# A change to a kernel

A Trainium2 kernel in Tile for eight cores. Each change is traced through the code before it is run; then its result is given, and at the end why.

## The inputs

From the reference program:

~~~python
D_MODEL = 1024
BATCH = 1
SEQ = 1024
DEPTH = 1
GRID_W = 64
CTX_LEN = 256
N_MIXERS = 2
N_HY_LAYERS = (DEPTH + N_MIXERS - 1) // N_MIXERS
N_ML_LAYERS = DEPTH // N_MIXERS
EPS = 1e-6
SHORT_W = 3
HY_EMB_BANDS = 16
HY_EMB_DIM = 1 + 2 * HY_EMB_BANDS
HY_FILTER_WIDTH = 64
HY_MAX_DECAY = math.log(1e-2) / 0.3
HY_MIN_DECAY = math.log(1e-2) / 1.5
ML_INNER = 2 * D_MODEL
ML_HEADS = 4
ML_HEAD_DIM = ML_INNER // ML_HEADS
ML_QKV_BLOCK = 4
ML_N_BLOCKS = ML_INNER // ML_QKV_BLOCK
ML_CHUNK = 128
ML_NORM_EPS = 1e-5
FFN_HIDDEN = 2816
kernel_name = 'hyena_mlstm_prefix_dit'
~~~

## The kernel

This version passes the check below.

~~~python
import math
import ml_dtypes
import numpy as np
import concourse.bass as bass
from concourse import mybir
BF = mybir.dt.bfloat16
F32 = mybir.dt.float32
ACT = mybir.ActivationFunctionType
ALU = mybir.AluOpType
G8 = [list(range(8))]
S8 = ("core_a", "core_b", "hbm")
CB = [(0, 128), (128, 128), (256, 96)]
H = math.sqrt(0.5)
EPS = 1e-6
SYNC = mybir.DependencyInfo(mybir.DependencyClass.Sync, mybir.DependencyReason.DATA)
def input_shard_spec():
    return {
        "x": (None, S8, None),
        "c": (None, S8),
        "mod_w": (None, S8, None),
        "hy_bias": (None, S8),
        "ffn_conv_w": (None, None, None, S8),
        "ffn_conv_b": (None, S8),
    }
def _bf(a):
    return np.ascontiguousarray(np.asarray(a, dtype=np.float32).astype(ml_dtypes.bfloat16))
def _dft_tables():
    j = np.arange(256)
    p = np.arange(128)
    ks = [8 * p, 4 + 8 * p] + [k1 + 8 * (p + 128 * hb) for k1 in (1, 2, 3) for hb in range(2)]
    ks = np.stack(ks)
    th = 2 * np.pi * ((j[:, None, None] * ks[None]) % 2048) / 2048
    c, s = np.cos(th), np.sin(th)
    s[:, 0, 0] = (-1.0) ** j
    w = np.full((8, 128), 2 / 2048.0)
    w[0, 0] = 1 / 2048.0
    ic = np.transpose(c, (1, 2, 0)) * w[:, :, None]
    isn = np.transpose(s, (1, 2, 0)) * w[:, :, None]
    tf = np.stack([c, s], axis=1).reshape(2, 128, 2, 8, 128).transpose(1, 0, 2, 3, 4)
    ti = np.stack([isn, ic], axis=2).transpose(1, 0, 2, 3)
    return _bf(tf), _bf(ti)
def _pos():
    L = 1024
    t = np.linspace(0.0, 1.0, L, dtype=np.float32)[:, None]
    w = (2.0 * math.pi * np.arange(L, dtype=np.float32)[:, None] / L).astype(np.float32)
    bands = np.linspace(1e-4, 15, 16, dtype=np.float32)[None, :]
    pos = np.concatenate([t, np.cos(bands * w), -np.sin(bands * w)], axis=-1).astype(np.float32)
    mx, mn = math.log(1e-2) / 0.3, math.log(1e-2) / 1.5
    deltas = np.linspace(mn, mx, 1024, dtype=np.float32)
    dec = np.exp(-t * np.abs(deltas)[None, :])
    dec = dec.reshape(8, 128, 8, 128).transpose(2, 1, 0, 3)
    return np.ascontiguousarray(pos.T.reshape(33, 8, 128).transpose(1, 0, 2)), _bf(dec)
def kernel(tc, ins, outs):
    nc = tc.nc
    ins = {k: v[:] for k, v in ins.items()}
    tf_np, ti_np = _dft_tables()
    pos_np, dec_np = _pos()
    eye = np.eye(128, dtype=np.float32)
    eyes_np = _bf(np.stack([eye, -eye, H * eye, -H * eye], axis=1))
    tf_d = nc.inline_tensor(tf_np, name="c_tf")
    ti_d = nc.inline_tensor(ti_np, name="c_ti")
    tin_d = nc.inline_tensor(np.ascontiguousarray(-ti_np[:, 2:8, 0, :]), name="c_tin")
    tfn_d = nc.inline_tensor(np.ascontiguousarray(-tf_np[:, :, 1, 2:8, :]), name="c_tfn")
    pos_d = nc.inline_tensor(pos_np, name="c_pos")
    dec_d = nc.inline_tensor(dec_np, name="c_dec")
    eyes_d = nc.inline_tensor(eyes_np, name="c_eyes")
    from contextlib import ExitStack
    with ExitStack() as es:
        P = es.enter_context(tc.sbuf_pool(name="main", bufs=1))
        PS = es.enter_context(tc.psum_pool(name="ps", bufs=1))
        def sb(shape, dt, name, tag=None):
            return P.tile(shape, dt, name=name, tag=tag or name)
        def psb(name="mm", bufs=7):
            return PS.tile([128, 512], F32, name=name, tag=name, bufs=bufs)
        def pst():
            return PS.tile([128, 512], BF, name="tr", tag="mm", bufs=7)
        def after(inst, earlier):
            tc.add_manual_dep(inst.ins, earlier.ins.name, SYNC, reason="load order")
        bulk = []
        def ld(out, in_, dep=None, dist=3):
            i = nc.sync.dma_start(out=out, in_=in_)
            if len(bulk) >= dist:
                after(i, bulk[-dist])
            if dep is not None:
                after(i, dep)
            bulk.append(i)
            return i
        crow = sb([1, 128], BF, "crow")
        nc.sync.dma_start(out=crow[:], in_=ins["c"])
        eyes = sb([128, 4, 128], BF, "eyes")
        nc.sync.dma_start(out=eyes[:, 0, :], in_=eyes_d[:, 0, :])
        ident, nident, hident, nhident = (eyes[:, i, :] for i in range(4))
        xo = sb([128, 1024], BF, "xo")
        nc.sync.dma_start(out=xo[:], in_=ins["x"][0])
        mw1 = sb([128, 16, 128], BF, "mw1")
        nc.sync.dma_start(out=mw1[:], in_=ins["mod_w"][0][:, 0:2048].rearrange("p (j n) -> p j n", n=128))
        rt = sb([128, 128], BF, "rt")
        nc.vector.memset(rt[:], 0.0)
        def row(r0, ap, eng=None):
            (eng or nc.gpsimd).dma_start(out=rt[r0:r0 + ap.shape[0], 0:ap.shape[1]], in_=ap)
        fr4 = sb([4, 64], BF, "fr4")
        for i, n in enumerate(("hy_f_b1", "hy_f_b2", "hy_f_b3", "hy_freq")):
            nc.gpsimd.dma_start(out=fr4[i:i + 1, :], in_=ins[n])
        fw1b = sb([33, 64], BF, "fw1b")
        nc.sync.dma_start(out=fw1b[:], in_=ins["hy_f_w1"][0])
        fw23b = sb([64, 2, 64], BF, "fw23b")
        nc.sync.dma_start(out=fw23b[:, 0, :], in_=ins["hy_f_w2"][0])
        nc.sync.dma_start(out=fw23b[:, 1, :], in_=ins["hy_f_w3"][0])
        pid = nc.sync.partition_id()
        def own(n):
            return bass.ds(pid * n, n)
        post = sb([33, 128], F32, "post")
        nc.sync.dma_start(out=post[:], in_=pos_d[:, :, :][bass.ds(pid, 1)].rearrange("o a b -> (o a) b"))
        win = sb([128, 8, 3, 128], BF, "win")
        winv = ins["hy_w_in"][0].rearrange("(k p) (s n) -> p k s n", p=128, s=3)
        def ld_win(s, dep=None):
            ld(win[:, :, s, :], winv[:, :, s, own(128)], dep=dep)
        ld_win(1)
        ld_win(2)
        rtb = sb([16, 128], BF, "rtb")
        nc.vector.memset(rtb[:], 0.0)
        rt2 = sb([48, 128], BF, "rt2")
        nc.vector.memset(rt2[:], 0.0)
        def rowd(r0, n, ap):
            nc.sync.dma_start(out=rtb[r0:r0 + n, :], in_=ap)
        rowd(0, 3, ins["hy_b_in"][0].rearrange("(k n) -> k n", k=3)[:, own(128)])
        rowd(3, 9, ins["hy_sc_w"][0].rearrange("s (k n) -> (s k) n", k=3)[:, own(128)])
        nc.sync.dma_start(out=rtb[15:16, :], in_=ins["hy_bias"])
        rowd(12, 3, ins["hy_sc_b"][0].rearrange("(k n) -> k n", k=3)[:, own(128)])
        row(8, ins["norm_g"].rearrange("o i (k p) -> (o i k) p", p=128))
        row(32, ins["mod_b"].rearrange("o (k p) -> (o k) p", p=128))
        dmy = sb([128, 4], F32, "dmy")
        nc.vector.memset(dmy[:], 1.0)
        epsc = sb([128, 1], F32, "epsc")
        nc.vector.memset(epsc[:], EPS)
        def warm(func, src):
            nc.scalar.activation(dmy[0:1, 1:2], src, func, scale=0.0, bias=dmy[0:1, 0:1])
        warm(ACT.Silu, dmy[0:1, 0:1])
        ones = sb([128, 128], BF, "ones")
        nc.vector.memset(ones[:], 1.0)
        negh = sb([128, 1], F32, "negh")
        nc.vector.memset(negh[:], -0.5)
        srow = sb([1, 128], BF, "srow")
        nc.scalar.activation(srow[:], crow[:], ACT.Silu)
        pt0 = psb()
        nc.tensor.matmul(pt0[:, 0:1], srow[:], ones[0:1, 0:1], start=True, stop=True)
        scT = sb([128, 1], BF, "scT")
        nc.vector.tensor_copy(scT[:], pt0[:, 0:1])
        def rsqrt(out, in_):
            nc.vector.tensor_scalar(out, in_, 1.0 / 1024, EPS, ALU.mult, ALU.add)
            nc.gpsimd.tensor_tensor(out, out, negh[:], ALU.pow)
        ss = sb([128, 2], F32, "ss")
        rst = sb([128, 1], F32, "rst")
        junk = sb([128, 2, 1024], BF, "junk")
        nc.scalar.activation(junk[:, 0, 0:512], xo[:, 0:512], ACT.Square, accum_out=ss[:, 0:1])
        nc.vector.scalar_tensor_tensor(out=junk[:, 1, 0:512], in0=xo[:, 512:1024], scalar=1.0, in1=xo[:, 512:1024], op0=ALU.mult, op1=ALU.mult, accum_out=ss[:, 1:2])
        nc.vector.tensor_tensor(rst[:], ss[:, 0:1], ss[:, 1:2], ALU.add)
        rsqrt(rst[:], rst[:])
        dgx = sb([128, 128], BF, "dgx")
        nc.vector.tensor_scalar(dgx[:], ident, rst[:], None, ALU.mult)
        uo = sb([128, 8, 128], BF, "uo")
        for h in range(2):
            ps = psb()
            for d in range(4):
                dd = 4 * h + d
                nc.tensor.matmul(ps[:, d * 128:(d + 1) * 128], xo[:, dd * 128:(dd + 1) * 128], dgx[:], start=True, stop=True)
            o = uo[:, 4 * h:4 * h + 4].rearrange("p d t -> p (d t)")
            if h == 0:
                nc.vector.tensor_copy(o, ps[:])
            else:
                ulast = nc.scalar.copy(o, ps[:])
        ug = [sb([128, 8, 4, 128], BF, f"ug{i}", f"xs{i}") for i in range(2)]
        m1g = sb([128, 8, 16], F32, "m1g")
        h3g = sb([64, 8, 128], BF, "h3g")
        ccm = tc.collective(replica_groups=G8, shared_outs=[t[:] for t in ug] + [m1g[:], h3g[:]], sems=4)
        cc = ccm.__enter__()
        def spin(n):
            ps = psb()
            for _ in range(n):
                nc.tensor.matmul(ps[:], ones[:], xo[:, 0:512], start=True, stop=True)
        pf = pst()
        nc.tensor.transpose(pf[0:64, 0:4], fr4[:], ident[0:4, 0:4])
        fp = sb([64, 4], F32, "fp")
        nc.vector.tensor_copy(fp[:], pf[0:64, 0:4])
        frs = sb([64, 4], F32, "frs")
        nc.vector.tensor_scalar(frs[:, 3:4], fp[:, 3:4], 1.0 / (2 * math.pi), None, ALU.mult)
        nc.vector.tensor_scalar(frs[:, 0:3], fp[:, 0:3], frs[:, 3:4], None, ALU.mult)
        fw1 = sb([33, 64], F32, "fw1")
        nc.vector.tensor_copy(fw1[:], fw1b[:])
        fw23 = sb([64, 2, 64], F32, "fw23")
        nc.vector.tensor_copy(fw23[:], fw23b[:])
        MAGIC = 12582912.0
        def mlp(l, hin):
            ps = psb()
            w = fw1[:] if l == 0 else fw23[:, l - 1, :]
            nc.tensor.matmul(ps[0:64, 0:128], w, hin[:], start=True, stop=True)
            u = sb([64, 128], F32, f"fu{l}")
            nc.vector.tensor_scalar(u[:], ps[0:64, 0:128], frs[:, 3:4], frs[:, l:l + 1], ALU.mult, ALU.add)
            rr = sb([64, 128], F32, f"frr{l}")
            nc.vector.tensor_scalar(rr[:], u[:], MAGIC, MAGIC, ALU.add, ALU.subtract)
            nc.vector.tensor_tensor(u[:], u[:], rr[:], ALU.subtract)
            hcur = sb([64, 128], F32 if l < 2 else BF, f"fh{l}")
            nc.scalar.activation(hcur[:], u[:], ACT.Sin, scale=6.283185)
            spin(4 if l else 3)
            return hcur
        pm1 = psb()
        for j in range(16):
            nc.tensor.matmul(pm1[:, j:j + 1], mw1[:, j, :], scT[:], start=True, stop=True)
        m1s = sb([128, 16], F32, "m1s")
        nc.vector.tensor_copy(m1s[:], pm1[:, 0:16])
        pta = sb([128, 80], F32, "pta")
        ptr0 = pst()
        nc.tensor.transpose(ptr0[:, 0:80], rt[0:80, :], ident[0:80, 0:80])
        nc.vector.tensor_copy(pta[:], ptr0[:, 0:80])
        hcur = mlp(0, post)
        cc.remote_dma_broadcast_einops(m1g[:], m1s[:], remote_sem=cc.sems[2], repeat="R p f -> S p R f")
        for i in range(2):
            cc.remote_dma_broadcast_einops(ug[i][:].rearrange("p r d t -> p r (d t)"), uo[:, 4 * i:4 * i + 4].rearrange("p d t -> p (d t)"), remote_sem=cc.sems[i], repeat="R p f -> S p R f")
        wo = sb([64, 2, 128], BF, "wo")
        ld(wo[:], ins["hy_f_wout"][0].rearrange("a (s n) -> a s n", s=2)[:, :, own(128)])
        dec = sb([128, 8, 128], BF, "dec")
        ld(dec[:], dec_d[:, :, :, :][bass.ds(pid, 1)].rearrange("o a b c -> (o a) b c"))
        ld_win(0)
        ld(eyes[:, 1:4, :], eyes_d[:, 1:4, :])
        tf = sb([128, 2, 2, 8, 128], BF, "tf")
        for jb in range(2):
            ld(tf[:, jb], tf_d[:, jb])
        tfn = sb([128, 2, 6, 128], BF, "tfn")
        ld(tfn[:], tfn_d[:, :, :, :])
        mw2 = [sb([128, 16, 128], BF, f"mw2{i}") for i in range(2)]
        for i in range(2):
            ld(mw2[i][:], ins["mod_w"][0][:, 2048 + 2048 * i:4096 + 2048 * i].rearrange("p (j n) -> p j n", n=128))
        ti = sb([128, 8, 2, 256], BF, "ti")
        ld(ti[:, 0:4], ti_d[:, 0:4])
        ld(ti[:, 4:8], ti_d[:, 4:8])
        tin = sb([128, 6, 256], BF, "tin")
        ld(tin[:], tin_d[:, :, :])
        wout = sb([128, 8, 1024], BF, "wout")
        wov = ins["hy_w_out"][0].rearrange("(k p) n -> p k n", p=128)
        for i in range(4):
            ld(wout[:, 2 * i:2 * i + 2], wov[:, 2 * i:2 * i + 2])
        wup = sb([128, 8, 2, 352], BF, "wup")
        wupv = ins["ffn_w_up"][0].rearrange("(k p) (s n) -> p k s n", p=128, s=2)
        for s in (1, 0):
            for kk in range(2):
                ld(wup[:, 4 * kk:4 * kk + 4, s, :], wupv[:, 4 * kk:4 * kk + 4, s, own(352)])
        fgbc = sb([128, 1024], BF, "fgbc")
        ld(fgbc[:], ins["final_g"].unsqueeze(0).broadcast_to([128, 1024]))
        cw = ins["ffn_conv_w"][0].rearrange("a b c -> (a b) c")
        for i, (c0, cn) in enumerate(CB):
            ld(rt2[9 * i:9 * i + 9, 0:cn], cw[:, c0:c0 + cn])
            ld(rt2[27 + i:28 + i, 0:cn], ins["ffn_conv_b"][:, c0:c0 + cn])
        ld(rt2[32:40, :], ins["hy_b_out"].rearrange("o (k p) -> (o k) p", p=128))
        wdn = []
        wdv = ins["ffn_w_down"][0].rearrange("(r n) d -> n r d", n=352)
        def load_wdn(i, tag, dep=None):
            c0, cn = CB[i]
            t = sb([128, 8, 1024], BF, f"wdn{i}", tag)
            for hh in range(4):
                ld(t[0:cn, 2 * hh:2 * hh + 2, :], wdv[c0:c0 + cn, 2 * hh:2 * hh + 2, :], dep=dep if hh == 0 else None)
            wdn.append(t)
        load_wdn(0, "wdn0")
        load_wdn(1, "wdn1")
        for i, t in ((2, m1g), (0, ug[0]), (1, ug[1])):
            cc.wait_inc(cc.sems[i], 16, acquire=[t[:]])
        hcur = mlp(1, hcur)
        mod1 = sb([128, 16], F32, "mod1")
        nc.vector.tensor_reduce(mod1[:], m1g[:].rearrange("p r j -> p j r"), mybir.AxisListType.X, ALU.add)
        nc.vector.tensor_tensor(mod1[:], mod1[:], pta[:, 32:48], ALU.add)
        A1 = sb([128, 8], F32, "A1")
        a1i = nc.vector.scalar_tensor_tensor(out=A1[:], in0=mod1[:, 8:16], scalar=1.0, in1=pta[:, 8:16], op0=ALU.add, op1=ALU.mult)
        sh1b = sb([128, 8], BF, "sh1b")
        nc.vector.tensor_copy(sh1b[:], mod1[:, 0:8])
        bin_ = sb([128, 3], F32, "bin")
        def fold(s):
            pb = psb()
            for k in range(8):
                nc.tensor.matmul(pb[:, 0:1], win[:, k, s, :], sh1b[:, k:k + 1], start=(k == 0), stop=(k == 7))
            nc.vector.tensor_tensor(bin_[:, s:s + 1], pb[:, 0:1], ptb[:, s:s + 1], ALU.add)
            for k in range(8):
                w = win[:, k, s, :]
                (nc.vector if s else nc.gpsimd).tensor_scalar(w, w, A1[:, k:k + 1], None, ALU.mult)
        ptb = sb([128, 16], F32, "ptb")
        ptr1 = pst()
        nc.tensor.transpose(ptr1[:, 0:16], rtb[:], ident[0:16, 0:16])
        nc.vector.tensor_copy(ptb[:], ptr1[:, 0:16])
        fold(1)
        hcur = mlp(2, hcur)
        cc.remote_dma_broadcast_einops(h3g[:], hcur[:], remote_sem=cc.sems[3], repeat="R p f -> S p R f")
        cc.wait_inc(cc.sems[3], 16, acquire=[h3g[:]])
        ccm.__exit__(None, None, None)
        dsc = sb([128, 9, 128], BF, "dsc")
        for i in range(9):
            after(nc.vector.tensor_scalar(dsc[:, i], ident, ptb[:, 3 + i:4 + i], None, ALU.mult), a1i)
        pp = sb([128, 3, 1026], BF, "pp")
        nc.gpsimd.memset(pp[:, :, 0:1], 0.0)
        nc.gpsimd.memset(pp[:, :, 1025:1026], 0.0)
        x0c = sb([128, 1024], BF, "x0c")
        x1c = sb([128, 1024], BF, "x1c")
        z = sb([128, 1024], BF, "z")
        def proj(s, ps, kk, qs=(0, 1), dep=None):
            for q in qs:
                for k in range(4 * kk, 4 * kk + 4):
                    i = nc.tensor.matmul(ps[q][:], win[:, k, s, :], ug[kk][:, 4 * q:4 * q + 4, k % 4, :], start=(k == 0), stop=(k == 7))
                    if dep is not None:
                        after(i, dep)
                if kk == 1:
                    nc.scalar.activation(pp[:, s, 1 + q * 512:1 + (q + 1) * 512], ps[q][:], ACT.Identity, bias=bin_[:, s:s + 1])
            return i
        def sconv(s):
            for q in range(2):
                ps = psb()
                for tap in range(3):
                    nc.tensor.matmul(ps[:], dsc[:, tap * 3 + s], pp[:, s, q * 512 + tap:q * 512 + tap + 512], start=(tap == 0), stop=(tap == 2))
                sl = slice(q * 512, (q + 1) * 512)
                if s == 2:
                    nc.vector.scalar_tensor_tensor(out=z[:, sl], in0=ps[:], scalar=ptb[:, 12 + s:13 + s], in1=x1c[:, sl], op0=ALU.add, op1=ALU.mult)
                else:
                    if s == 1:
                        nc.scalar.activation(x1c[:, sl], ps[:], ACT.Identity, bias=ptb[:, 13:14])
                    else:
                        nc.scalar.activation(x0c[:, sl], ps[:], ACT.Identity, bias=rinv[:, 1:2], scale=rinv[:, 0:1])
        pj = {s: [psb(), psb()] for s in (1, 2)}
        proj(1, pj[1], 0)
        fold(2)
        proj(1, pj[1], 1)
        proj(2, pj[2], 0)
        ff = sb([128, 2, 8, 128], BF, "ff")
        fabs = sb([128, 2, 8, 128], BF, "fabs")
        wof = wo[:].rearrange("p a b -> p (a b)")
        for b in range(0, 8, 2):
            ps = psb()
            for i in range(2):
                fflast = nc.tensor.matmul(ps[:, i * 256:(i + 1) * 256], h3g[:, b + i, :], wof, start=True, stop=True)
            pv = ps[:].rearrange("p (b a c) -> p a b c", b=2, a=2)
            nc.vector.tensor_tensor(ff[:, :, b:b + 2, :], pv, dec[:, b:b + 2, :].unsqueeze(1).broadcast_to([128, 2, 2, 128]), ALU.mult)
            if b == 0:
                nc.vector.memset(ff[0:1, 1, 0, :], 0.0)
        for i in range(2):
            nc.scalar.activation(fabs[:, i], ff[:, i], ACT.Abs)
        fold(0)
        proj(2, pj[2], 1, dep=fflast)
        eo = sb([128, 2, 4, 256], BF, "eo")
        f_ = ff[:, 0].rearrange("p (a j) c -> p a (j c)", a=4)
        g_ = ff[:, 1].rearrange("p (a j) c -> p a (j c)", a=4)
        nc.vector.tensor_tensor(eo[:, 0], f_, g_, ALU.add)
        nc.vector.tensor_tensor(eo[:, 1], f_, g_, ALU.subtract)
        kc = sb([128, 2, 2, 256], BF, "kc")
        kb = sb([128, 3, 2, 2, 256], BF, "kb")
        tmp = sb([128, 4, 2, 256], BF, "ktmp")
        z0, z1, z2, z3 = (eo[:, :, a] for a in range(4))
        s02, s13, hs, hd = (tmp[:, i] for i in range(4))
        tt = nc.vector.tensor_tensor
        tt(s02, z0, z2, ALU.add)
        tt(s13, z1, z3, ALU.add)
        tt(kc[:, 0], s02, s13, ALU.add)
        tt(kc[:, 1], s02, s13, ALU.subtract)
        tt(kb[:, 1, 0], z0, z2, ALU.subtract)
        tt(kb[:, 1, 1], z1, z3, ALU.subtract)
        nc.vector.tensor_scalar(hs, s13, H, None, ALU.mult)
        nc.vector.tensor_scalar(hd, kb[:, 1, 1], H, None, ALU.mult)
        tt(kb[:, 0, 0], z0, hd, ALU.add)
        tt(kb[:, 0, 1], z2, hs, ALU.add)
        tt(kb[:, 2, 0], z0, hd, ALU.subtract)
        tt(kb[:, 2, 1], hs, z2, ALU.subtract)
        sconv(1)
        sconv(2)
        pj0 = [psb(), psb()]
        proj(0, pj0, 0)
        proj(0, pj0, 1)
        psn = psb()
        for i in range(16):
            nc.tensor.matmul(psn[:, 0:1], fabs[:, i // 8, i % 8, :], ones[:, 0:1], start=(i == 0), stop=(i == 15))
        bnT = sb([128, 1], BF, "bnT")
        nc.vector.tensor_tensor(bnT[:], psn[:, 0:1], ptb[:, 15:16], ALU.mult)
        rinv = sb([128, 2], F32, "rinv")
        nc.vector.reciprocal(rinv[:, 0:1], psn[:, 0:1])
        nc.vector.tensor_tensor(rinv[:, 1:2], rinv[:, 0:1], ptb[:, 12:13], ALU.mult)
        psr = psb()
        nc.tensor.matmul(psr[0:1, 0:128], bnT[:], ident, start=True, stop=True)
        bnrm = sb([1, 128], BF, "bnrm")
        nc.vector.tensor_copy(bnrm[:], psr[0:1, 0:128])
        pm2 = psb()
        for j in range(32):
            nc.tensor.matmul(pm2[:, j:j + 1], mw2[j // 16][:, j % 16, :], scT[:], start=True, stop=True)
        m2s = sb([128, 32], F32, "m2s")
        nc.vector.tensor_copy(m2s[:], pm2[:, 0:32])
        m2g = sb([128, 8, 32], F32, "m2g")
        with tc.collective(replica_groups=G8, shared_outs=[m2g[:]], sems=1) as cc:
            cc.remote_dma_broadcast_einops(m2g[:], m2s[:], remote_sem=cc.sems[0], repeat="R p f -> S p R f")
            cc.wait_inc(cc.sems[0], 16, acquire=[m2g[:]])
        def dft(real, pair, nimag, rim, gi, extra=None):
            ps = psb()
            for bb in range(2):
                blk = 2 * gi + bb
                r = ps[:, bb * 256:bb * 256 + 128]
                i_ = ps[:, bb * 256 + 128:bb * 256 + 256]
                rl = [(tf[:, jb, 0, blk, :], real(0, bb, jb) if gi == 0 else pair(gi - 1, 0, jb)) for jb in range(2)]
                if gi == 0:
                    il = [(tf[:, jb, 1, blk, :], real(1, bb, jb)) for jb in range(2)]
                else:
                    rl += [(tfn[:, jb, blk - 2, :], nimag(gi - 1, jb)) for jb in range(2)]
                    il = [(tf[:, jb, 0, blk, :], pair(gi - 1, 1, jb)) for jb in range(2)]
                    il += [(tf[:, jb, 1, blk, :], rim(gi - 1, jb)) for jb in range(2)]
                if extra is not None:
                    rl.append(extra)
                for out, lst in ((r, rl), (i_, il)):
                    for n, (a, b) in enumerate(lst):
                        nc.tensor.matmul(out, a, b, start=(n == 0), stop=(n == len(lst) - 1))
            return ps
        KK = sb([128, 8, 2, 128], BF, "KK", "mw20")
        KD = sb([128, 128], BF, "KD")
        def half(ap, jb):
            return ap[:, jb * 128:(jb + 1) * 128]
        for gi in (0, 2, 1, 3):
            ps = dft(lambda w, cc_, jb: half(kc[:, cc_, w], jb), lambda c, i, jb: half(kb[:, c, i, i], jb), lambda c, jb: half(kb[:, c, 1, 0], jb), lambda c, jb: half(kb[:, c, 0, 1], jb), gi, (ones[0:1, :], bnrm[:]))
            nc.scalar.copy(KK[:, 2 * gi:2 * gi + 2].rearrange("p b s c -> p (b s c)"), ps[:])
            if gi == 0:
                psq = psb()
                for jb in range(2):
                    nc.tensor.matmul(psq[0:1, 0:128], tf[:, jb, 1, 0, 0:1], half(kc[:, 0, 0], jb), start=(jb == 0), stop=False)
                nc.tensor.matmul(psq[0:1, 0:128], ones[0:1, 0:1], bnrm[:], start=False, stop=True)
                nc.vector.tensor_copy(KD[:], KK[:, 0, 0, :])
                nc.vector.memset(KK[0:1, 0, 1, :], 0.0)
                nc.vector.tensor_copy(KD[0:1, :], psq[0:1, 0:128])
        zc = sb([128, 2, 2, 128], BF, "zc")
        zb = sb([128, 3, 2, 2, 128], BF, "zb")
        I, N, HI, NH = ident, nident, hident, nhident
        combos = [
            (zc[:], [{0: I, 1: I, 2: I, 3: I}, {0: I, 1: N, 2: I, 3: N}]),
            (zb[:, 1], [{0: I, 2: N}, {1: I, 3: N}]),
            (zb[:, 0], [{0: I, 1: HI, 3: NH}, {1: HI, 2: I, 3: HI}]),
            (zb[:, 2], [{0: I, 1: NH, 3: HI}, {1: HI, 2: N, 3: HI}]),
        ]
        for ci, (dst, rows) in enumerate(combos):
            ps = psb()
            for o, coef in enumerate(rows):
                for jb in range(2):
                    off = (o * 2 + jb) * 128
                    its = sorted(coef.items())
                    for n, (a, m) in enumerate(its):
                        t0 = a * 256 + jb * 128
                        nc.tensor.matmul(ps[:, off:off + 128], z[:, t0:t0 + 128], m, start=(n == 0), stop=(n == len(its) - 1))
            if ci % 2 == 1:
                nc.vector.tensor_copy(dst.rearrange("p a b c -> p (a b c)"), ps[:])
            else:
                nc.scalar.copy(dst.rearrange("p a b c -> p (a b c)"), ps[:])
        Y = sb([128, 8, 2, 128], BF, "Y", "mw1")
        for gi in (0, 2, 1, 3):
            ps = dft(lambda w, cc_, jb: zc[:, cc_, jb, :], lambda c, i, jb: zb[:, c, i, jb, :], lambda c, jb: zb[:, c, 1, jb, :], lambda c, jb: zb[:, c, 0, jb, :], gi)
            Z = P.tile([128, 2, 2, 128], BF, name="Z", tag="Z", bufs=2)
            nc.scalar.copy(Z[:].rearrange("p a b c -> p (a b c)"), ps[:])
            m1 = P.tile([128, 2, 2, 128], BF, name="cm1", tag="cm1", bufs=2)
            m2 = P.tile([128, 2, 2, 128], BF, name="cm2", tag="cm2", bufs=2)
            sl = slice(2 * gi, 2 * gi + 2)
            k1b = KK[:, sl, 0, :].unsqueeze(2).broadcast_to([128, 2, 2, 128])
            k2b = KK[:, sl, 1, :].unsqueeze(2).broadcast_to([128, 2, 2, 128])
            nc.vector.tensor_tensor(m1[:], Z[:], k1b, ALU.mult)
            if gi == 0:
                nc.vector.tensor_tensor(m1[:, 0, 1, :], Z[:, 0, 1, :], KD[:], ALU.mult)
            nc.vector.tensor_tensor(m2[:], Z[:], k2b, ALU.mult)
            nc.vector.tensor_tensor(Y[:, sl, 0, :], m1[:, :, 0, :], m2[:, :, 1, :], ALU.subtract)
            nc.vector.tensor_tensor(Y[:, sl, 1, :], m1[:, :, 1, :], m2[:, :, 0, :], ALU.add)
        sconv(0)
        gsb = sb([128, 4, 2, 256], BF, "gsb", "junk")
        for gi, slot in ((0, 0), (2, 1), (1, 2), (3, 3)):
            ps = psb()
            if gi == 0:
                for blk in range(2):
                    o = ps[:, blk * 256:(blk + 1) * 256]
                    nc.tensor.matmul(o, Y[:, blk, 0, :], ti[:, blk, 1, :], start=True, stop=False)
                    nc.tensor.matmul(o, Y[:, blk, 1, :], ti[:, blk, 0, :], start=False, stop=True)
            else:
                gc, gs = ps[:, 0:256], ps[:, 256:512]
                for n, blk in enumerate((2 * gi, 2 * gi + 1)):
                    nc.tensor.matmul(gc, Y[:, blk, 0, :], ti[:, blk, 1, :], start=(n == 0), stop=False)
                    nc.tensor.matmul(gc, Y[:, blk, 1, :], ti[:, blk, 0, :], start=False, stop=(n == 1))
                for n, blk in enumerate((2 * gi, 2 * gi + 1)):
                    nc.tensor.matmul(gs, Y[:, blk, 0, :], tin[:, blk - 2, :], start=(n == 0), stop=False)
                    nc.tensor.matmul(gs, Y[:, blk, 1, :], ti[:, blk, 1, :], start=False, stop=(n == 1))
            nc.scalar.copy(gsb[:, slot].rearrange("p a b -> p (a b)"), ps[:])
        spin(14)
        ve = nc.vector
        uv = sb([128, 2, 256], BF, "uv")
        ve.tensor_tensor(uv[:, 0], gsb[:, 0, 0], gsb[:, 0, 1], ALU.add)
        ve.tensor_tensor(uv[:, 1], gsb[:, 0, 0], gsb[:, 0, 1], ALU.subtract)
        eA = sb([128, 2, 256], BF, "eA")
        eB = sb([128, 2, 256], BF, "eB")
        ve.tensor_tensor(eA[:], uv[:], gsb[:, 1], ALU.add)
        ve.tensor_tensor(eB[:], uv[:], gsb[:, 1], ALU.subtract)
        pr = sb([128, 2, 256], BF, "pr")
        qt = sb([128, 2, 256], BF, "qt")
        ve.tensor_tensor(pr[:], gsb[:, 2], gsb[:, 3], ALU.add)
        ve.tensor_tensor(qt[:], gsb[:, 2], gsb[:, 3], ALU.subtract)
        yb = sb([128, 4, 256], BF, "yb", "z")
        ml = sb([128, 2, 256], BF, "ml")
        ve.tensor_tensor(yb[:, 0], eA[:, 0], pr[:, 0], ALU.add)
        ve.tensor_tensor(yb[:, 2], eB[:, 0], qt[:, 1], ALU.add)
        ve.tensor_tensor(ml[:, 0], pr[:, 1], qt[:, 0], ALU.add)
        ve.tensor_tensor(ml[:, 1], pr[:, 1], qt[:, 0], ALU.subtract)
        ve.scalar_tensor_tensor(out=yb[:, 1], in0=ml[:, 0], scalar=H, in1=eA[:, 1], op0=ALU.mult, op1=ALU.add)
        ve.scalar_tensor_tensor(out=yb[:, 3], in0=ml[:, 1], scalar=H, in1=eB[:, 1], op0=ALU.mult, op1=ALU.add)
        qq = sb([128, 1024], BF, "qq", "x1c")
        ve.tensor_tensor(qq[:], yb[:].rearrange("p a b -> p (a b)"), x0c[:], ALU.mult)
        qg = sb([128, 8, 128], BF, "qg")
        with tc.collective(replica_groups=G8, shared_outs=[qg[:]], sems=1) as cc:
            cc.remote_dma_broadcast_einops(qg[:], qq[:], remote_sem=cc.sems[0], rearrange="R p (S f) -> S p R f")
            cc.wait_inc(cc.sems[0], 16, acquire=[qg[:]])
        mod2 = sb([128, 32], F32, "mod2")
        nc.vector.tensor_reduce(mod2[:], m2g[:].rearrange("p r j -> p j r"), mybir.AxisListType.X, ALU.add)
        nc.vector.tensor_tensor(mod2[:], mod2[:], pta[:, 48:80], ALU.add)
        g1, sh2, g2 = mod2[:, 0:8], mod2[:, 8:16], mod2[:, 24:32]
        A2 = sb([128, 8], F32, "A2")
        nc.vector.scalar_tensor_tensor(out=A2[:], in0=mod2[:, 16:24], scalar=1.0, in1=pta[:, 16:24], op0=ALU.add, op1=ALU.mult)
        ptc = sb([128, 48], F32, "ptc")
        ptr = pst()
        nc.tensor.transpose(ptr[:, 0:48], rt2[0:48, :], ident[0:48, 0:48])
        nc.vector.tensor_copy(ptc[:], ptr[:, 0:48])
        gb = sb([128, 8], F32, "gb")
        nc.vector.tensor_tensor(gb[:], g1, ptc[:, 32:40], ALU.mult)
        xT = sb([128, 8, 128], F32, "xT", "ff")
        for d in range(8):
            ptx = pst()
            nc.tensor.transpose(ptx[:, 0:128], xo[:, d * 128:(d + 1) * 128], ident)
            nc.scalar.activation(xT[:, d], ptx[:, 0:128], ACT.Identity, bias=gb[:, d:d + 1])
        dcw = sb([128, 27, 128], BF, "dcw", "pp")
        x1T = sb([128, 8, 128], F32, "x1T", "fabs")
        sq = sb([128, 8, 128], BF, "sq", "dec")
        pss = PS.tile([128, 512], F32, name="acc", tag="acc", bufs=1)
        for d in range(8):
            ps = psb()
            for r in range(8):
                nc.tensor.matmul(ps[:, 0:128], wout[:, r, d * 128:(d + 1) * 128], qg[:, r, :], start=(r == 0), stop=(r == 7))
            nc.vector.scalar_tensor_tensor(out=x1T[:, d], in0=ps[:, 0:128], scalar=g1[:, d:d + 1], in1=xT[:, d], op0=ALU.mult, op1=ALU.add)
            nc.scalar.activation(sq[:, d], x1T[:, d], ACT.Square)
        for d in range(8):
            nc.tensor.matmul(pss[:, 0:128], ones[:], sq[:, d], start=(d == 0), stop=(d == 7))
        rs2 = sb([128, 128], F32, "rs2")
        ln2 = sb([128, 128], F32, "ln2")
        nc.scalar.activation(ln2[:], pss[:, 0:128], ACT.Ln, scale=1.0 / 1024, bias=epsc[:])
        nc.scalar.activation(rs2[:], ln2[:], ACT.Exp, scale=-0.5)
        warm(ACT.Silu, rs2[0:1, 0:1])
        u2 = sb([128, 8, 128], BF, "u2", "uo")
        for d in range(8):
            t = P.tile([128, 128], F32, name="u2t", tag="u2t", bufs=3)
            nc.vector.scalar_tensor_tensor(out=t[:], in0=x1T[:, d], scalar=A2[:, d:d + 1], in1=rs2[:], op0=ALU.mult, op1=ALU.mult)
            nc.scalar.activation(u2[:, d], t[:], ACT.Identity, bias=sh2[:, d:d + 1])
        u2g = [sb([128, 8, 4, 128], BF, f"u2g{i}", f"xs{i}") for i in range(2)]
        with tc.collective(replica_groups=G8, shared_outs=[t[:] for t in u2g], sems=2) as cc:
            for i in range(2):
                cc.remote_dma_broadcast_einops(u2g[i][:].rearrange("p r d t -> p r (d t)"), u2[:, 4 * i:4 * i + 4].rearrange("p d t -> p (d t)"), remote_sem=cc.sems[i], repeat="R p f -> S p R f")
            for i in range(2):
                cc.wait_inc(cc.sems[i], 16, acquire=[u2g[i][:]])
        gpad = sb([128, 3, 18, 66], BF, "gpad", "tf")
        nc.gpsimd.memset(gpad[:], 0.0)
        sg = sb([128, 3, 1024], BF, "sg", "win")
        hid = sb([128, 3, 1024], BF, "hid", "kb")
        nc.gpsimd.memset(hid[96:128, 2, :], 0.0)
        hg = sb([128, 3, 8, 128], BF, "hg", "ti")
        PE_TAPS = [(0, 1), (0, 1, 2), (0, 1, 2, 3)]
        for c in range(3):
            for tap in PE_TAPS[c]:
                i = 9 * c + tap
                nc.vector.tensor_scalar(dcw[:, i], ident, ptc[:, i:i + 1], None, ALU.mult)
        def up(ps, s, c, q, kk):
            c0, cn = CB[c]
            for k in range(4 * kk, 4 * kk + 4):
                i = nc.tensor.matmul(ps[0:cn, :], wup[:, k, s, c0:c0 + cn], u2g[kk][:, 4 * q:4 * q + 4, k % 4, :], start=(k == 0), stop=(k == 7))
            return i
        gps = {}
        for c in range(3):
            for q in range(2):
                gps[c, q] = psb()
                first = up(gps[c, q], 1, c, q, 0)
                if c == 0 and q == 0:
                    load_wdn(2, "wout", first)
        for c in range(3):
            cn = CB[c][1]
            for q in range(2):
                up(gps[c, q], 1, c, q, 1)
                nc.scalar.copy(gpad[0:cn, c, 1 + 8 * q:9 + 8 * q, 1:65], gps[c, q][0:cn, :].rearrange("p (r x) -> p r x", x=64))
        def conv_gate(c):
            cn = CB[c][1]
            acc = sb([128, 1024], F32, f"cacc{c}", ("mw1", "junk", "ktmp")[c])
            rest = [t for t in range(9) if t not in PE_TAPS[c]]
            def win_(tap, r0, nr):
                dy, dx = tap // 3, tap % 3
                return gpad[0:cn, c, r0 + dy:r0 + dy + nr, dx:dx + 64]
            for q in range(2):
                ps = psb()
                for n, tap in enumerate(PE_TAPS[c]):
                    nc.tensor.matmul(ps[0:cn, :], dcw[0:cn, 9 * c + tap, 0:cn], win_(tap, 8 * q, 8), start=(n == 0), stop=(n == len(PE_TAPS[c]) - 1))
                nc.vector.scalar_tensor_tensor(out=acc[0:cn, q * 512:(q + 1) * 512].rearrange("p (r x) -> p r x", x=64), in0=win_(rest[0], 8 * q, 8), scalar=ptc[0:cn, 9 * c + rest[0]:9 * c + rest[0] + 1], in1=ps[0:cn, :].rearrange("p (r x) -> p r x", x=64), op0=ALU.mult, op1=ALU.add)
            av = acc[0:cn, :].rearrange("p (r x) -> p r x", x=64)
            for tap in rest[1:]:
                nc.vector.scalar_tensor_tensor(out=av, in0=win_(tap, 0, 16), scalar=ptc[0:cn, 9 * c + tap:9 * c + tap + 1], in1=av, op0=ALU.mult, op1=ALU.add)
            last = nc.scalar.activation(sg[0:cn, c, :], acc[0:cn, :], ACT.Silu, bias=ptc[0:cn, 27 + c:28 + c])
            for q in range(2):
                ps = psb()
                for kk in range(2):
                    up(ps, 0, c, q, kk)
                nc.vector.tensor_tensor(hid[0:cn, c, q * 512:(q + 1) * 512], ps[0:cn, :], sg[0:cn, c, q * 512:(q + 1) * 512], ALU.mult)
            with tc.collective(replica_groups=G8, shared_outs=[hg[:, c]], sems=1) as cc:
                cc.remote_dma_broadcast_einops(hg[:, c], hid[:, c], remote_sem=cc.sems[0], rearrange="R p (S f) -> S p R f")
                cc.wait_inc(cc.sems[0], 16, acquire=[hg[:, c]])
        for c in range(3):
            conv_gate(c)
        x1 = sb([128, 1024], F32, "x1", "mw20")
        identf = sb([128, 128], F32, "identf")
        nc.gpsimd.tensor_copy(identf[:], ident)
        g2bc = sb([128, 1024], F32, "g2bc", "eo")
        for d in range(8):
            ps = psb()
            nc.tensor.transpose(ps[:, 0:128], x1T[:, d], identf[:])
            nc.scalar.copy(x1[:, d * 128:(d + 1) * 128], ps[:, 0:128])
            dg = P.tile([128, 128], BF, name="dg2", tag="dg2", bufs=2)
            nc.gpsimd.tensor_scalar(dg[:], ident, g2[:, d:d + 1], None, ALU.mult)
            ps = psb()
            nc.tensor.matmul(ps[:, 0:128], ones[:], dg[:], start=True, stop=True)
            nc.scalar.copy(g2bc[:, d * 128:(d + 1) * 128], ps[:, 0:128])
        pd = [psb(), psb()]
        def down(c, hh):
            cn = CB[c][1]
            for r in range(8):
                nc.tensor.matmul(pd[hh][:], hg[0:cn, c, r, :], wdn[c][0:cn, r, hh * 512:(hh + 1) * 512], start=(c == 0 and r == 0), stop=(c == 2 and r == 7))
        for c in range(3):
            for hh in range(2):
                down(c, hh)
        x2 = sb([128, 1024], F32, "x2", "mw21")
        jk = sb([128, 1024], BF, "jk", "x0c")
        sf = sb([128, 2], F32, "sf")
        for hh in range(2):
            sl = slice(hh * 512, (hh + 1) * 512)
            nc.vector.tensor_tensor(x2[:, sl], pd[hh][:], g2bc[:, sl], ALU.mult)
            nc.vector.tensor_tensor(x2[:, sl], x2[:, sl], x1[:, sl], ALU.add)
            nc.scalar.activation(jk[:, sl], x2[:, sl], ACT.Square, accum_out=sf[:, hh:hh + 1])
        rs3 = sb([128, 1], F32, "rs3")
        nc.vector.tensor_tensor(rs3[:], sf[:, 0:1], sf[:, 1:2], ALU.add)
        rsqrt(rs3[:], rs3[:])
        oo = sb([128, 1024], BF, "oo")
        nc.vector.scalar_tensor_tensor(out=oo[:], in0=x2[:], scalar=rs3[:], in1=fgbc[:], op0=ALU.mult, op1=ALU.mult)
        og = sb([128, 8, 1024], BF, "og", "wdn0")
        with tc.collective(replica_groups=G8, shared_outs=[og[:]], sems=1) as cc:
            cc.remote_dma_broadcast_einops(og[:], oo[:], remote_sem=cc.sems[0], repeat="R p f -> S p R f")
            cc.wait_inc(cc.sems[0], 16, acquire=[og[:]])
        nc.sync.dma_start(out=outs[0][0].rearrange("(r p) d -> p r d", p=128), in_=og[:])
~~~

## The check

Each version is built for the chip and then run in the instruction-level simulator with its race detector on. The run must end, and the outputs must be finite and agree with the reference within bounds. A version can fail by a data race, a semaphore race, a deadlock, NaN or inf, wrong values, a read of memory that it has not written, or a refusal by the build. The simulator fills memory that was never written with NaN and refuses most reads of bytes that still belong to an earlier tile. Tile gives a tile its slot at its first write; tiles of one tag take their slots in the order in which the code first writes them, while other ready work may be reordered; a deadlock over slots is found when the kernel is built.

## Change 1, to the kernel above

~~~diff
--- before.py
+++ after.py
@@ -246,11 +246,6 @@
                 ld(wup[:, 4 * kk:4 * kk + 4, s, :], wupv[:, 4 * kk:4 * kk + 4, s, own(352)])
         fgbc = sb([128, 1024], BF, "fgbc")
         ld(fgbc[:], ins["final_g"].unsqueeze(0).broadcast_to([128, 1024]))
-        cw = ins["ffn_conv_w"][0].rearrange("a b c -> (a b) c")
-        for i, (c0, cn) in enumerate(CB):
-            ld(rt2[9 * i:9 * i + 9, 0:cn], cw[:, c0:c0 + cn])
-            ld(rt2[27 + i:28 + i, 0:cn], ins["ffn_conv_b"][:, c0:c0 + cn])
-        ld(rt2[32:40, :], ins["hy_b_out"].rearrange("o (k p) -> (o k) p", p=128))
         wdn = []
         wdv = ins["ffn_w_down"][0].rearrange("(r n) d -> n r d", n=352)
         def load_wdn(i, tag, dep=None):
@@ -289,6 +284,11 @@
         cc.remote_dma_broadcast_einops(h3g[:], hcur[:], remote_sem=cc.sems[3], repeat="R p f -> S p R f")
         cc.wait_inc(cc.sems[3], 16, acquire=[h3g[:]])
         ccm.__exit__(None, None, None)
+        cw = ins["ffn_conv_w"][0].rearrange("a b c -> (a b) c")
+        for i, (c0, cn) in enumerate(CB):
+            nc.gpsimd.dma_start(out=rt2[9 * i:9 * i + 9, 0:cn], in_=cw[:, c0:c0 + cn])
+            nc.gpsimd.dma_start(out=rt2[27 + i:28 + i, 0:cn], in_=ins["ffn_conv_b"][:, c0:c0 + cn])
+        nc.gpsimd.dma_start(out=rt2[32:40, :], in_=ins["hy_b_out"].rearrange("o (k p) -> (o k) p", p=128))
         dsc = sb([128, 9, 128], BF, "dsc")
         for i in range(9):
             after(nc.vector.tensor_scalar(dsc[:, i], ident, ptb[:, 3 + i:4 + i], None, ALU.mult), a1i)
@@ -365,9 +365,6 @@
         tt(kb[:, 2, 1], hs, z2, ALU.subtract)
         sconv(1)
         sconv(2)
-        pj0 = [psb(), psb()]
-        proj(0, pj0, 0)
-        proj(0, pj0, 1)
         psn = psb()
         for i in range(16):
             nc.tensor.matmul(psn[:, 0:1], fabs[:, i // 8, i % 8, :], ones[:, 0:1], start=(i == 0), stop=(i == 15))
@@ -380,6 +377,9 @@
         nc.tensor.matmul(psr[0:1, 0:128], bnT[:], ident, start=True, stop=True)
         bnrm = sb([1, 128], BF, "bnrm")
         nc.vector.tensor_copy(bnrm[:], psr[0:1, 0:128])
+        pj0 = [psb(), psb()]
+        proj(0, pj0, 0)
+        proj(0, pj0, 1)
         pm2 = psb()
         for j in range(32):
             nc.tensor.matmul(pm2[:, j:j + 1], mw2[j // 16][:, j % 16, :], scT[:], start=True, stop=True)
@@ -408,6 +408,28 @@
                     for n, (a, b) in enumerate(lst):
                         nc.tensor.matmul(out, a, b, start=(n == 0), stop=(n == len(lst) - 1))
             return ps
+        zc = sb([128, 2, 2, 128], BF, "zc")
+        zb = sb([128, 3, 2, 2, 128], BF, "zb")
+        I, N, HI, NH = ident, nident, hident, nhident
+        combos = [
+            (zc[:], [{0: I, 1: I, 2: I, 3: I}, {0: I, 1: N, 2: I, 3: N}]),
+            (zb[:, 1], [{0: I, 2: N}, {1: I, 3: N}]),
+            (zb[:, 0], [{0: I, 1: HI, 3: NH}, {1: HI, 2: I, 3: HI}]),
+            (zb[:, 2], [{0: I, 1: NH, 3: HI}, {1: HI, 2: N, 3: HI}]),
+        ]
+        for ci, (dst, rows) in enumerate(combos):
+            ps = psb()
+            for o, coef in enumerate(rows):
+                for jb in range(2):
+                    off = (o * 2 + jb) * 128
+                    its = sorted(coef.items())
+                    for n, (a, m) in enumerate(its):
+                        t0 = a * 256 + jb * 128
+                        nc.tensor.matmul(ps[:, off:off + 128], z[:, t0:t0 + 128], m, start=(n == 0), stop=(n == len(its) - 1))
+            if ci % 2 == 1:
+                nc.vector.tensor_copy(dst.rearrange("p a b c -> p (a b c)"), ps[:])
+            else:
+                nc.scalar.copy(dst.rearrange("p a b c -> p (a b c)"), ps[:])
         KK = sb([128, 8, 2, 128], BF, "KK", "mw20")
         KD = sb([128, 128], BF, "KD")
         def half(ap, jb):
@@ -423,28 +445,6 @@
                 nc.vector.tensor_copy(KD[:], KK[:, 0, 0, :])
                 nc.vector.memset(KK[0:1, 0, 1, :], 0.0)
                 nc.vector.tensor_copy(KD[0:1, :], psq[0:1, 0:128])
-        zc = sb([128, 2, 2, 128], BF, "zc")
-        zb = sb([128, 3, 2, 2, 128], BF, "zb")
-        I, N, HI, NH = ident, nident, hident, nhident
-        combos = [
-            (zc[:], [{0: I, 1: I, 2: I, 3: I}, {0: I, 1: N, 2: I, 3: N}]),
-            (zb[:, 1], [{0: I, 2: N}, {1: I, 3: N}]),
-            (zb[:, 0], [{0: I, 1: HI, 3: NH}, {1: HI, 2: I, 3: HI}]),
-            (zb[:, 2], [{0: I, 1: NH, 3: HI}, {1: HI, 2: N, 3: HI}]),
-        ]
-        for ci, (dst, rows) in enumerate(combos):
-            ps = psb()
-            for o, coef in enumerate(rows):
-                for jb in range(2):
-                    off = (o * 2 + jb) * 128
-                    its = sorted(coef.items())
-                    for n, (a, m) in enumerate(its):
-                        t0 = a * 256 + jb * 128
-                        nc.tensor.matmul(ps[:, off:off + 128], z[:, t0:t0 + 128], m, start=(n == 0), stop=(n == len(its) - 1))
-            if ci % 2 == 1:
-                nc.vector.tensor_copy(dst.rearrange("p a b c -> p (a b c)"), ps[:])
-            else:
-                nc.scalar.copy(dst.rearrange("p a b c -> p (a b c)"), ps[:])
         Y = sb([128, 8, 2, 128], BF, "Y", "mw1")
         for gi in (0, 2, 1, 3):
             ps = dft(lambda w, cc_, jb: zc[:, cc_, jb, :], lambda c, i, jb: zb[:, c, i, jb, :], lambda c, jb: zb[:, c, 1, jb, :], lambda c, jb: zb[:, c, 0, jb, :], gi)
@@ -479,6 +479,21 @@
                     nc.tensor.matmul(gs, Y[:, blk, 0, :], tin[:, blk - 2, :], start=(n == 0), stop=False)
                     nc.tensor.matmul(gs, Y[:, blk, 1, :], ti[:, blk, 1, :], start=False, stop=(n == 1))
             nc.scalar.copy(gsb[:, slot].rearrange("p a b -> p (a b)"), ps[:])
+        mod2 = sb([128, 32], F32, "mod2")
+        nc.vector.tensor_reduce(mod2[:], m2g[:].rearrange("p r j -> p j r"), mybir.AxisListType.X, ALU.add)
+        nc.vector.tensor_tensor(mod2[:], mod2[:], pta[:, 48:80], ALU.add)
+        g1, sh2, g2 = mod2[:, 0:8], mod2[:, 8:16], mod2[:, 24:32]
+        A2 = sb([128, 8], F32, "A2")
+        nc.vector.scalar_tensor_tensor(out=A2[:], in0=mod2[:, 16:24], scalar=1.0, in1=pta[:, 16:24], op0=ALU.add, op1=ALU.mult)
+        sh2b = sb([128, 8], BF, "sh2b")
+        nc.vector.tensor_copy(sh2b[:], sh2)
+        pbu = psb()
+        for s in range(2):
+            for c, (c0, cn) in enumerate(CB):
+                for k in range(8):
+                    nc.tensor.matmul(pbu[0:cn, 3 * s + c:3 * s + c + 1], wup[:, k, s, c0:c0 + cn], sh2b[:, k:k + 1], start=(k == 0), stop=(k == 7))
+        bup = sb([128, 6], F32, "bup")
+        nc.scalar.copy(bup[:], pbu[:, 0:6])
         spin(14)
         ve = nc.vector
         uv = sb([128, 2, 256], BF, "uv")
@@ -506,12 +521,6 @@
         with tc.collective(replica_groups=G8, shared_outs=[qg[:]], sems=1) as cc:
             cc.remote_dma_broadcast_einops(qg[:], qq[:], remote_sem=cc.sems[0], rearrange="R p (S f) -> S p R f")
             cc.wait_inc(cc.sems[0], 16, acquire=[qg[:]])
-        mod2 = sb([128, 32], F32, "mod2")
-        nc.vector.tensor_reduce(mod2[:], m2g[:].rearrange("p r j -> p j r"), mybir.AxisListType.X, ALU.add)
-        nc.vector.tensor_tensor(mod2[:], mod2[:], pta[:, 48:80], ALU.add)
-        g1, sh2, g2 = mod2[:, 0:8], mod2[:, 8:16], mod2[:, 24:32]
-        A2 = sb([128, 8], F32, "A2")
-        nc.vector.scalar_tensor_tensor(out=A2[:], in0=mod2[:, 16:24], scalar=1.0, in1=pta[:, 16:24], op0=ALU.add, op1=ALU.mult)
         ptc = sb([128, 48], F32, "ptc")
         ptr = pst()
         nc.tensor.transpose(ptr[:, 0:48], rt2[0:48, :], ident[0:48, 0:48])
@@ -524,33 +533,42 @@
             nc.tensor.transpose(ptx[:, 0:128], xo[:, d * 128:(d + 1) * 128], ident)
             nc.scalar.activation(xT[:, d], ptx[:, 0:128], ACT.Identity, bias=gb[:, d:d + 1])
         dcw = sb([128, 27, 128], BF, "dcw", "pp")
+        for k in range(8):
+            nc.vector.tensor_scalar(wup[:, k], wup[:, k], A2[:, k:k + 1], None, ALU.mult)
         x1T = sb([128, 8, 128], F32, "x1T", "fabs")
+        x1b = sb([128, 8, 128], BF, "x1b", "uo")
         sq = sb([128, 8, 128], BF, "sq", "dec")
+        u2g = [sb([128, 8, 4, 128], BF, f"u2g{i}", f"xs{i}") for i in range(2)]
+        rsg = sb([128, 8, 128], BF, "rsg")
         pss = PS.tile([128, 512], F32, name="acc", tag="acc", bufs=1)
-        for d in range(8):
-            ps = psb()
-            for r in range(8):
-                nc.tensor.matmul(ps[:, 0:128], wout[:, r, d * 128:(d + 1) * 128], qg[:, r, :], start=(r == 0), stop=(r == 7))
-            nc.vector.scalar_tensor_tensor(out=x1T[:, d], in0=ps[:, 0:128], scalar=g1[:, d:d + 1], in1=xT[:, d], op0=ALU.mult, op1=ALU.add)
-            nc.scalar.activation(sq[:, d], x1T[:, d], ACT.Square)
-        for d in range(8):
-            nc.tensor.matmul(pss[:, 0:128], ones[:], sq[:, d], start=(d == 0), stop=(d == 7))
-        rs2 = sb([128, 128], F32, "rs2")
-        ln2 = sb([128, 128], F32, "ln2")
-        nc.scalar.activation(ln2[:], pss[:, 0:128], ACT.Ln, scale=1.0 / 1024, bias=epsc[:])
-        nc.scalar.activation(rs2[:], ln2[:], ACT.Exp, scale=-0.5)
-        warm(ACT.Silu, rs2[0:1, 0:1])
-        u2 = sb([128, 8, 128], BF, "u2", "uo")
-        for d in range(8):
-            t = P.tile([128, 128], F32, name="u2t", tag="u2t", bufs=3)
-            nc.vector.scalar_tensor_tensor(out=t[:], in0=x1T[:, d], scalar=A2[:, d:d + 1], in1=rs2[:], op0=ALU.mult, op1=ALU.mult)
-            nc.scalar.activation(u2[:, d], t[:], ACT.Identity, bias=sh2[:, d:d + 1])
-        u2g = [sb([128, 8, 4, 128], BF, f"u2g{i}", f"xs{i}") for i in range(2)]
-        with tc.collective(replica_groups=G8, shared_outs=[t[:] for t in u2g], sems=2) as cc:
-            for i in range(2):
-                cc.remote_dma_broadcast_einops(u2g[i][:].rearrange("p r d t -> p r (d t)"), u2[:, 4 * i:4 * i + 4].rearrange("p d t -> p (d t)"), remote_sem=cc.sems[i], repeat="R p f -> S p R f")
-            for i in range(2):
-                cc.wait_inc(cc.sems[i], 16, acquire=[u2g[i][:]])
+        with tc.collective(replica_groups=G8, shared_outs=[t[:] for t in u2g] + [rsg[:]], sems=3) as cc:
+            for d in range(8):
+                ps = psb()
+                for r in range(8):
+                    nc.tensor.matmul(ps[:, 0:128], wout[:, r, d * 128:(d + 1) * 128], qg[:, r, :], start=(r == 0), stop=(r == 7))
+                nc.vector.scalar_tensor_tensor(out=x1T[:, d], in0=ps[:, 0:128], scalar=g1[:, d:d + 1], in1=xT[:, d], op0=ALU.mult, op1=ALU.add)
+                nc.scalar.copy(x1b[:, d], x1T[:, d])
+                nc.scalar.activation(sq[:, d], x1T[:, d], ACT.Square)
+                if d % 4 == 3:
+                    i = d // 4
+                    cc.remote_dma_broadcast_einops(u2g[i][:].rearrange("p r d t -> p r (d t)"), x1b[:, 4 * i:4 * i + 4].rearrange("p d t -> p (d t)"), remote_sem=cc.sems[i], repeat="R p f -> S p R f")
+            for d in range(8):
+                nc.tensor.matmul(pss[:, 0:1], sq[:, d], ones[:, 0:1], start=(d == 0), stop=(d == 7))
+            rs2 = sb([128, 1], F32, "rs2")
+            rsqrt(rs2[:], pss[:, 0:1])
+            dgr = sb([128, 128], BF, "dgr")
+            nc.vector.tensor_scalar(dgr[:], ident, rs2[:], None, ALU.mult)
+            ps = psb()
+            nc.tensor.matmul(ps[:, 0:128], ones[:], dgr[:], start=True, stop=True)
+            rsb = sb([128, 128], BF, "rsb")
+            nc.vector.tensor_copy(rsb[:], ps[:, 0:128])
+            cc.remote_dma_broadcast_einops(rsg[:], rsb[:], remote_sem=cc.sems[2], repeat="R p f -> S p R f")
+            for i, t in enumerate((*u2g, rsg)):
+                cc.wait_inc(cc.sems[i], 16, acquire=[t[:]])
+        spin(20)
+        for k in range(8):
+            t = u2g[k // 4][:, :, k % 4, :]
+            nc.vector.tensor_tensor(t, t, rsg[:], ALU.mult)
         gpad = sb([128, 3, 18, 66], BF, "gpad", "tf")
         nc.gpsimd.memset(gpad[:], 0.0)
         sg = sb([128, 3, 1024], BF, "sg", "win")
@@ -567,18 +585,21 @@
             for k in range(4 * kk, 4 * kk + 4):
                 i = nc.tensor.matmul(ps[0:cn, :], wup[:, k, s, c0:c0 + cn], u2g[kk][:, 4 * q:4 * q + 4, k % 4, :], start=(k == 0), stop=(k == 7))
             return i
-        gps = {}
-        for c in range(3):
-            for q in range(2):
-                gps[c, q] = psb()
-                first = up(gps[c, q], 1, c, q, 0)
-                if c == 0 and q == 0:
-                    load_wdn(2, "wout", first)
+        gps = {(c, q): psb() for c in range(3) for q in range(2)}
+        def upk(c, q, k):
+            c0, cn = CB[c]
+            return nc.tensor.matmul(gps[c, q][0:cn, :], wup[:, k, 1, c0:c0 + cn], u2g[k // 4][:, 4 * q:4 * q + 4, k % 4, :], start=(k == 0), stop=(k == 7))
+        for k in range(4):
+            for c in range(3):
+                for q in range(2):
+                    first = upk(c, q, k)
+        load_wdn(2, "wout", first)
         for c in range(3):
             cn = CB[c][1]
             for q in range(2):
-                up(gps[c, q], 1, c, q, 1)
-                nc.scalar.copy(gpad[0:cn, c, 1 + 8 * q:9 + 8 * q, 1:65], gps[c, q][0:cn, :].rearrange("p (r x) -> p r x", x=64))
+                for k in range(4, 8):
+                    upk(c, q, k)
+                nc.scalar.activation(gpad[0:cn, c, 1 + 8 * q:9 + 8 * q, 1:65], gps[c, q][0:cn, :].rearrange("p (r x) -> p r x", x=64), ACT.Identity, bias=bup[0:cn, 3 + c:4 + c])
         def conv_gate(c):
             cn = CB[c][1]
             acc = sb([128, 1024], F32, f"cacc{c}", ("mw1", "junk", "ktmp")[c])
@@ -599,7 +620,7 @@
                 ps = psb()
                 for kk in range(2):
                     up(ps, 0, c, q, kk)
-                nc.vector.tensor_tensor(hid[0:cn, c, q * 512:(q + 1) * 512], ps[0:cn, :], sg[0:cn, c, q * 512:(q + 1) * 512], ALU.mult)
+                nc.vector.scalar_tensor_tensor(out=hid[0:cn, c, q * 512:(q + 1) * 512], in0=ps[0:cn, :], scalar=bup[0:cn, c:c + 1], in1=sg[0:cn, c, q * 512:(q + 1) * 512], op0=ALU.add, op1=ALU.mult)
             with tc.collective(replica_groups=G8, shared_outs=[hg[:, c]], sems=1) as cc:
                 cc.remote_dma_broadcast_einops(hg[:, c], hid[:, c], remote_sem=cc.sems[0], rearrange="R p (S f) -> S p R f")
                 cc.wait_inc(cc.sems[0], 16, acquire=[hg[:, c]])
~~~

### Trace

1. The hunks in order.
 - The `rt2` loads leave the bulk chain. They become seven `nc.gpsimd.dma_start` calls after `ccm.__exit__`.
 - `pj0` and its two `proj(0, ...)` calls move behind `psn`, `psr` and `bnrm`. This touches PSUM tag `mm`, 7 slots.
 - The `zc`/`zb` block moves ahead of the `KK` loop (tag `mm`, 4 tiles).
 - `mod2` and `A2` move ahead of `spin(14)`. New there: `sh2b` [128,8], `pbu` (tag `mm`) and `bup` [128,6].
 - The old `mod2` block goes.
 - `wup` is scaled in place by `A2`. `x1b` takes tag `uo`, `rsg` is new, and the `u2g` collective opens before the output projection with `sems=3`. `ln2`, `u2t` and `warm` go. `rs2` becomes [128,1], and `dgr` and `rsb` appear.
 - The gate projection runs k-outer through `upk`, and `gpad` gets bias `bup[0:cn, 3 + c:4 + c]`.
 - `hid` is formed by `scalar_tensor_tensor` with `bup[0:cn, c:c + 1]`.

2. The `rt2` loads. Is any byte of `rt2` read before it is written? `nc.vector.memset(rt2[:], 0.0)` still covers all 48 rows, the seven DMAs follow it in code, and the reader `nc.tensor.transpose(ptr[:, 0:48], rt2[0:48, :], ident[0:48, 0:48])` comes much later. All are tracked accesses of one tile. Source and destination are both BF, so no cast arises. In the bulk list, `fgbc` is now followed directly by the `wdn` loads. `bulk[-dist]` still names an existing earlier DMA, so no index fails.

3. The `pj0` move. Can seven slots run out? Before it, `psn` is read by `tensor_tensor` and `reciprocal`, and `psr` by the `bnrm` copy. Neither needs `pj0`. The two `pj0` tiles are drained by the ScalarE activation into `pp[:, 0]`, which needs only `bin_`, filled by `fold(0)`. Next come `pm2`, then the `zc` tiles. Every `mm` tile has a reader that depends on nothing later, so no cycle forms.

4. The `zc`/`zb` move. Its inputs are `z`, written by `sconv(2)`, and the `eyes` columns, loaded early. Both precede the new place. `dft` takes `KK` operands from `kc`/`kb`, not from `zc`. The names `zc` and `zb` exist before the Y loop uses them. Nothing here breaks.

5. The move of `mod2`. It reads `m2g`, acquired by its own collective above, and `pta[:, 48:80]`. `A2` reads `pta[:, 16:24]`. The names `g1, sh2, g2` are defined before `gb` and the later users. Good.

6. The new bias block. The writes are `nc.tensor.matmul(pbu[0:cn, 3 * s + c:3 * s + c + 1], wup[:, k, s, c0:c0 + cn], sh2b[:, k:k + 1], start=(k == 0), stop=(k == 7))`. By hand, with `CB = [(0, 128), (128, 128), (256, 96)]` (s=1, c=1, not listed, fills rows 0..127 of column 4):
 - s=0, c=0: rows 0..127 of column 0.
 - s=0, c=1: rows 0..127 of column 1.
 - s=0, c=2: cn=96, rows 0..95 of column 2.
 - s=1, c=0: rows 0..127 of column 3.
 - s=1, c=2: rows 0..95 of column 5.

 Six groups share one bank, but each ends at k=7 before the next starts. The Trainium skill's PSUM page says `first_mm` clears only bits, not data, so finished columns keep their sums.

7. The read is `nc.scalar.copy(bup[:], pbu[:, 0:6])`, which is 128 partitions by 6 columns. Does some write cover rows 96..127 of columns 2 and 5? No other line writes `pbu`: no memset, and no matmul with M=128 on those columns. The PSUM page states that on the inactive partitions of a bank the data stay untouched. With M=96 the fourth quadrant is not even among the written quadrants. So 32 rows times 2 columns, 64 fp32 words, are read without this tile having written them.

8. What lies in those words? Counting `mm` tiles back from `pbu`: four inverse tiles (`gi` 3, 1, 2, 0), two from `sconv(0)`, then the Y `dft` tile for gi=3, the seventh back. If the slots rotate, that last tile held the bank, and it wrote all 128 rows of columns 0..511. Any other of these holders is also a full [128,512] writer, because the sconv and inverse tiles fill 128 rows by 512 columns. So the words are an earlier tile's data, and the simulator refuses such a read. That `bup[96:128, 2]` and `bup[96:128, 5]` have no later reader (`bup[0:cn, ...]` with cn=96) does not help, since the copy itself performs the read. Finding: an unowned read, on every schedule.

9. `wup` scaling. Does it overtake the bias matmuls, which need raw weights? `nc.vector.tensor_scalar(wup[:, k], wup[:, k], A2[:, k:k + 1], ...)` stands after them in code and writes bytes they read, so Tile orders it. The gate matmuls read the scaled bytes later. Math: the scaled weight applied to x1·rs, plus raw weight·sh2, equals the old projection up to rounding.

10. The collective. `x1b` takes slot `uo` ([128,8,128] BF, the same size), whose sends ended with the first collective. At d=3 the first half goes out, at d=7 the second; the halves are disjoint columns. `pss[:, 0:1]` accumulates sq·ones with tokens on partitions, all 128 rows. `rsqrt(rs2[:], pss[:, 0:1])` reads PSUM on VectorE, and the GpSimd pow touches only `rs2` and `negh` in SBUF, so the rule that GpSimd has no PSUM access holds. `ones` times `dgr` puts rs[t] on every partition. Each of three semaphores has one broadcast and one wait at 16, the same count as the other waits.

11. The multiply by `rsg`: `u2g[k // 4][:, :, k % 4, :]` is [128,8,128], which equals the shape of `rsg`. In place, same dtype, legal.

12. `upk`: six `gps` tiles of seven slots, first written in the order (0,0),(0,1),...,(2,1) at k=0, matching the code. Trip k=0 starts and k=7 stops each bank. `load_wdn(2, "wout", first)` waits for the k=3 matmul of (2,1), which does not depend on that load. No cycle.

13. Space: removed `ln2` 512, old `rs2` 512, `u2t` 1536, together 2560 bytes. Added `rsg` 2048, `dgr` 256, `rsb` 256 and small tiles of 4, 16 and 24, together 2604. The growth is 44 bytes before padding, too small to pursue.

14. `hid`: in0 in PSUM, in1 `sg` in SBUF, pointer scalar `bup`. One PSUM tensor input, so VectorE may take it. Columns c for s=0 and 3+c for s=1 match the writes.

15. Weighing: the only fault met is the full-height copy of `pbu`, certain on every schedule and reached before the final collectives. No refusal by the build is visible in the printed lines. The forecast is that the run stops at `nc.scalar.copy(bup[:], pbu[:, 0:6])` with a read of another tile's data.

Verdict before the run: it reads memory that it has not written, or goes out of bounds (chance of passing: 5 in 100).

### Result

The version read memory that it had not written, or went out of bounds.

~~~text
concourse.bass_interp.WorkerFailure: Worker process crashed during simulation: 1 (exit code 1), 2 (exit code 1), 3 (exit code 1), 4 (exit code 1), 5 (exit code 1), 6 (exit code 1), 7 (exit code 1), 8 (exit code 1)
Worker 1 raised RuntimeError: Attempt to read data for psum tensor mm_868 (id: 53) accessed memory that's potentially conflicting with
- mm_789 (line 74, id: 46)
(The other workers' errors are in this exception's `raised`, and on stderr.)
~~~

## Trying a fix

Step 7 found this fault. `mm_868` is `pbu`, read by `nc.scalar.copy(bup[:], pbu[:, 0:6])`; `mm_789` is the earlier tile still owning rows 96 to 127 of columns 2 and 5. The repair must read only written words. No printed line uses those rows of `bup`, so they need no value.

~~~diff
--- before.py
+++ after.py
@@ -494,5 +494,7 @@
                     nc.tensor.matmul(pbu[0:cn, 3 * s + c:3 * s + c + 1], wup[:, k, s, c0:c0 + cn], sh2b[:, k:k + 1], start=(k == 0), stop=(k == 7))
         bup = sb([128, 6], F32, "bup")
-        nc.scalar.copy(bup[:], pbu[:, 0:6])
+        for s in range(2):
+            nc.scalar.copy(bup[:, 3 * s:3 * s + 2], pbu[:, 3 * s:3 * s + 2])
+            nc.scalar.copy(bup[0:96, 3 * s + 2:3 * s + 3], pbu[0:96, 3 * s + 2:3 * s + 3])
         spin(14)
         ve = nc.vector
~~~

The four copies cover columns 0, 1, 3 and 4 on 128 rows and columns 2 and 5 on 96 rows, exactly what the matmuls wrote. The later readers take `bup[0:cn, ...]`, so they meet only written bytes. No tile or space is added. The remaining risk is a fault hidden behind this stop, in the three-semaphore collective, the in-place scaling or the rounding of scaled weights; the trace found none there, so a pass is likely. Chance of passing: 88 in 100.

The patched version passed the check.

The run confirms that the patched version passes the check; it was not run on a chip. The patch cures the fault: it reads no unwritten word and leaves the bias values as the change meant them. It gives up only the single copy, now four ScalarE copies, and no part of the change. The scaling, the three-semaphore collective and the moved blocks passed together with it, so no run tested any of them alone.

## Why change 1 failed

The rule that decides is the check's own: most reads of bytes that still belong to an earlier tile are refused, this ScalarE copy's among them, whether or not the value is used later. Before the change neither `pbu` nor `bup` existed, and the PSUM tiles filled on `cn` rows were read as `[0:cn, ...]`.

Only the checker objects: rows 96..127 of columns 2 and 5 reach no result. On a chip the old copy would move dead words (not run).

The trace in hindsight. Step 7 decided it, with step 6's rows and step 8's former holder. The recounts hold: 64 words, seven tiles back, 2560 bytes removed against 2604 added, 44 of growth.

Step 3 is false as worded: "Every `mm` tile has a reader". The `ps` of `spin` is written by matmuls and read by nothing. The tiles that step lists do have readers. Step 1's "runs k-outer" holds only for k=0..3: for k=4..7 the loop over k is inside each (c, q). Neither slip bears on the verdict.

The result confirms the unowned read. The patched version's pass shows, under the simulator, no further fault in the in-place `wup` scaling, the three-semaphore collective, the order of the `gps` slots or the space. No step rested on left-out lines.

To carry over. Where a new PSUM tile is filled by matmuls of unequal row counts, such as 128, 128 and 96, check that its evacuation reads only words that some write of that tile has covered, even if the surplus is never used afterwards.
